# A change to a kernel

A Trainium2 kernel in raw Bass. Each change is traced through the code before it is run; then its result is given, and at the end why.

## The inputs

From the reference program:

~~~python
D_MODEL = 1024
BATCH = 1
SEQ = 256
DEPTH = 2
CTX_LEN = 256
GRID_W = 64
CHUNK = 128
BRANCH_W = 512
N_BRANCH = 3
N_HEADS_RWKV = 8
HEAD_DIM_RWKV = BRANCH_W // N_HEADS_RWKV
DECAY_LORA = 64
AAA_LORA = 64
MV_LORA = 32
GATE_LORA = 128
N_HEADS_RET = 4
HEAD_DIM_RET = BRANCH_W // N_HEADS_RET
N_HEADS_HGRN = 4
HEAD_DIM_HGRN = BRANCH_W // N_HEADS_HGRN
D_FF = 4 * D_MODEL
ROPE_BASE = 10000.0
NORM_EPS = 1e-6
RWKV_LN_EPS = 64e-5
L2_EPS = 1e-12
RWKV_SIZES = (BRANCH_W, BRANCH_W, BRANCH_W, DECAY_LORA, DECAY_LORA, AAA_LORA, AAA_LORA, GATE_LORA)
N_RWKV_IN = 3 * BRANCH_W + 2 * DECAY_LORA + 2 * AAA_LORA + GATE_LORA
N_RET_IN = 4 * BRANCH_W
N_HGRN_IN = 5 * BRANCH_W
N_GATE_IN = N_BRANCH * D_MODEL
N_IN = N_RWKV_IN + N_RET_IN + N_HGRN_IN + N_GATE_IN
kernel_name = 'hybrid_rwkv7_retnet_hgrn2_prefix_dit'
~~~

The reference program's inputs, by name, type and shape:

~~~text
x: float32 [1, 256, 1024]
c: float32 [1, 1024]
ctx: float32 [1, 256, 1024]
c_ctx: float32 [1024]
ada_w: float32 [2, 1024, 6144]
ada_b: float32 [2, 6144]
norm1_w: float32 [2, 1024]
norm2_w: float32 [2, 1024]
w_in: float32 [2, 1024, 9600]
rwkv_mu: float32 [2, 1920]
rwkv_w0: float32 [2, 2, 512]
rwkv_w_up: float32 [2, 2, 64, 512]
rwkv_a0: float32 [2, 2, 512]
rwkv_a_up: float32 [2, 2, 64, 512]
rwkv_g_up: float32 [2, 128, 512]
rwkv_k_k: float32 [2, 512]
rwkv_k_a: float32 [2, 512]
rwkv_r_k: float32 [2, 512]
rwkv_lnx_w: float32 [2, 512]
rwkv_lnx_b: float32 [2, 512]
rwkv_v0: float32 [1, 512]
rwkv_v_down: float32 [1, 1024, 32]
rwkv_v_up: float32 [1, 32, 512]
ret_decay: float32 [2, 2, 4]
hgrn_lb: float32 [2, 2, 512]
hgrn_norm_w: float32 [2, 512]
w_branch: float32 [2, 3, 512, 1024]
w_out: float32 [2, 1024, 1024]
mlp_w1: float32 [2, 1024, 4096]
mlp_w2: float32 [2, 4096, 1024]
final_norm_w: float32 [1024]
~~~

## The kernel

This version passes the check below. Parts that the changes do not touch are left out, as marked.

~~~python
import numpy as np
import concourse.bass as bass
import concourse.mybir as mybir
from contextlib import ExitStack
F32 = mybir.dt.float32
F32R = mybir.dt.float32r
U32 = mybir.dt.uint32
ALU = mybir.AluOpType
ACT = mybir.ActivationFunctionType
P = 128
D = 1024
KT = D // P
N = 512
NC = 256
L = 2
BW = 512
NT = BW // P
C = 64
M = N // C
FF = 4 * D
GRID = 64
# ... lines 22 to 28 stand in the diff
K_STRICT, K_INCL, K_LEV = 512, 640, 768
K_HLEV = 1152
# ... lines 31 to 51 left out
RT_A = 11264
RT_CS, RT_LAG, RT_STRIP = 10240, 14336, 16640
RT_QK, RT_V, RT_O, RT_ROT = 19712, 21760, 23808, 25344
RW_D = [4096, 11776]
RW_SCR, RW_KK, RW_SQ, RW_KS, RW_VT = 19456, 21504, 22016, 22528, 23040
RW_RKV, RW_SMALL, RW_W, RW_VD = 23552, 25088, 26624, 28928
(KR, BT, KTI, LT, TT, ABT, MT, AKT, RR, YK, BTT, KTT, WW) = (
    0, 1024, 1536, 2048, 2560, 3072, 3584, 4096, 4608, 5120, 6144, 6656, 7168)
HG_F, HG_Q, HG_K, HG_A, HG_V, HG_T = 6144, 10240, 14336, 18432, 24576, 26624
# ... lines 61 to 75 stand in the diff
    out += [("ret", l, c, j) for c in range(NT) for j in range(3)]
    out += [("small", l, j) for j in range(3 if l == 0 else 4)]
    out += [("rw", l, c, j) for c in range(NT) for j in (1, 0, 2)]
    out += [("hf", l, h, j) for h in range(4) for j in range(4)]
    return out + [("hi", l, q) for q in range(4)]
def split_order(l):
    out = mixer_order(l)
    for f in range(KT):
        out += [("ga", l, f, b) for b in range(3)] + [("br", l, f, 0), ("br", l, f, 2)]
# ... lines 85 to 88 left out
def schedule_slots():
    out = []
    def ada(*place):
        for what in ADA_AT.get(place, ()):
            if what is not None:
                out.extend(("ada", *what, q) for q in range(4))
    for l in range(L):
        ada("start", l)
        for key in split_order(l):
            out.append(key)
            if key[0] == "ret" and key[3] == 1:
                ada("rk", l, key[2])
# ... lines 101 to 108 stand in the diff
        self.sem, self.name, self.log, self.known, self.n = ctx.enter_context(nc.semaphore(name)), name, log, known, 0
    def step(self, key=None, by=1):
        self.n += by
        if key is not None:
            self.also(key)
        return by
    def also(self, key):
        assert key not in self.log, key
        self.log[key] = (self.name, self.n)
    def at(self, *key):
        if self.known is None:
            return 1
        name, n = self.known[key]
        assert name == self.name, (key, name, self.name)
        return n
# ... lines 124 to 126 left out
        self.loaded, self.held, self.where, self.before = loaded, held, {}, []
# ... lines 128 to 130 left out
        self.before = sorted({self.held[i] for i in range(b, b + self.width) if i in self.held}, key=str)
# ... lines 132 to 136 left out
        drained = [self.known[("drained", *key)] for key in self.before]
# ... lines 138 to 141 left out
def build_program(nc, known, wts, wsm, vec, con, rcon, xin, xscr, vscr, out):
    log = {}
    with ExitStack() as ctx:
        place = {}
        def sb(name, shape, dt=F32):
            t = ctx.enter_context(nc.sbuf_tensor(name, shape, dt))
            place[name] = nc.sbuf_base - 4 * int(np.prod(shape[1:]))
            return t
        ring = sb("weight_ring", [P, RING, SLOT])
        high = sb("weights_high", [P, HIGHS, SLOT], F32R)
        hT = sb("normed", [P, KT, N])
        normed_hi = sb("normed_high", [P, KT, N], F32R)
        vfirst = sb("v_first", [P, NT, N])
# ... lines 155 to 162 stand in the diff
        ring_r = same_place("weight_ring", "weight_ring_parts", [P, RING, SLOT])
# ... lines 164 to 178 left out
        mid_filled, out_filled = counter("mid_filled"), counter("out_filled")
        vec_cond, act_cond = counter("vec_cond"), counter("act_cond")
        vec_norm, act_norm = counter("vec_norm"), counter("act_norm")
        vec_ret, act_ret, pool_ret = counter("vec_ret"), counter("act_ret"), counter("pool_ret")
        vec_rwkv, act_rwkv, pool_rwkv = counter("vec_rwkv"), counter("act_rwkv"), counter("pool_rwkv")
# ... lines 184 to 186 left out
        weights = [counter(f"weights_{i}") for i in range(RING)]
        loaded_vectors, loaded_x = counter("loaded_vectors"), counter("loaded_x")
        loaded_constants = counter("loaded_constants")
        loaded_ret_constants, loaded_small_weights = counter("loaded_ret_constants"), counter("loaded_small_weights")
# ... lines 191 to 206 left out
        split_at = {key: i for i, key in enumerate(splits)}
        def wk(off, n=N):
            return work[:, off:off + n]
# ... lines 210 to 226 left out
        def by_blocks(at, other, b, n, within=1):
# ... lines 228 to 231 left out
            return [(0, 0, NC), (1, NC, N)] if l < L - 1 else [(1, NC, N)]
        def rspan(l):
            s = live(l)
            return s[0][1], s[-1][2]
        def first_query(l):
            lo = rspan(l)[0]
            return lo, N - lo, lo // C
        def ada_steps(rows, what):
# ... lines 240 to 243 left out
        ret_order = [("P", 0), ("R", 0), ("P", 1), ("A", 0), ("R", 1), ("O", 0), ("P", 2), ("A", 1), ("N", 0), ("R", 2),
                     ("O", 1), ("P", 3), ("A", 2), ("N", 1), ("R", 3), ("O", 2), ("A", 3), ("N", 2), ("O", 3), ("N", 3)]
# ... lines 246 to 255 left out
        def _(eng):
            mm = nc.tensor.matmul
            def slot(*key):
                i = slot_at[key]
                eng.wait_ge(weights[i % RING].sem, 16 * (i // RING + 1))
                return ring[:, i % RING, :]
# ... lines 262 to 323 left out
            def norm(l, which):
# ... lines 325 to 331 left out
                mm(ps[:, 0:t1 - t0], ones, work[:, TN + 2560:TN + 2560 + t1 - t0], start=True, stop=True).then_inc(
                    out_filled.sem, out_filled.step(("squares summed", l, which)))
            rows = []
            def modulation(*place):
                for what in ADA_AT.get(place, ()):
                    finished = ada_steps(rows, what)
                    if what is not None:
# ... lines 339 to 350 stand in the diff
                        ps = outb.fill("ada columns", *before)
                        for free in outb.freed():
                            eng.wait_ge(*free)
                        for j in range(4):
                            last = mm(ps[:, 2 * j:2 * j + 2], wk(ROWS2 + P * j, P), kcol(K_SEL, 2), start=True, stop=True)
                        last.then_inc(out_filled.sem, out_filled.step(("ada columns", *before)))
            eng.wait_ge(loaded_vectors.sem, loaded_vectors.at("vectors"))
            eng.wait_ge(act_cond.sem, act_cond.at("cond silu"))
            for l in range(L):
# ... lines 360 to 365 left out
                for what, c in ret_order:
                    qk = RT_QK + 1024 * (c % 2)
                    A = RT_A + 1536 * (c % 2)
# ... lines 369 to 394 left out
                        eng.wait_ge(vec_ret.sem, vec_ret.at("drained", "rA", l, c, 2))
                        eng.wait_ge(act_ret.sem, act_ret.at("drained", "rv tile", l, 3))
# ... lines 397 to 431 left out
                        eng.wait_ge(act_rwkv.sem, act_rwkv.at("drained", "small", l, 3))
# ... lines 433 to 480 left out
                        eng.wait_ge(act_rwkv.sem, act_rwkv.at("drained", "vT", l, c))
# ... lines 482 to 490 left out
                                eng.wait_ge(vec_rwkv.sem, vec_rwkv.at("drained", "l1", l, c, d))
                            else:
                                eng.wait_ge(vec_rwkv.sem, vec_rwkv.at("drained", "dT", l, c, d, j - 1))
# ... lines 494 to 499 left out
                            eng.wait_ge(act_rwkv.sem, act_rwkv.at("drained", "Z", l, c, d, j))
                            if j > 1:
                                eng.wait_ge(vec_rwkv.sem, vec_rwkv.at("drained", "dR", l, c, d, j - 1))
# ... lines 503 to 515 left out
                        eng.wait_ge(vec_rwkv.sem, vec_rwkv.at("drained", "dR", l, c, d, 5))
# ... lines 517 to 522 left out
                        eng.wait_ge(act_rwkv.sem, act_rwkv.at("drained", "uk", l, c, d))
# ... lines 524 to 541 left out
                                    eng.wait_ge(vec_rwkv.sem, vec_rwkv.at("S", l, c, d, i))
                                if i == 1:
                                    eng.wait_ge(vec_rwkv.sem, vec_rwkv.at("drained", "pt", l, c, d))
# ... lines 545 to 559 left out
                                eng.wait_ge(vec_rwkv.sem, vec_rwkv.at("S", l, c, d, i))
# ... lines 561 to 564 left out
                                eng.wait_ge(vec_rwkv.sem, vec_rwkv.at("drained", "rr", l, c, d))
# ... lines 566 to 577 left out
                                last.then_inc(out_filled.sem, out_filled.step(("O", l, c, d)))
# ... lines 579 to 625 left out
                def hout(h):
                    eng.wait_ge(act_hgrn.sem, act_hgrn.at("drained", "hl", l, h, 7))
                    eng.wait_ge(act_hgrn.sem, act_hgrn.at("drained", "hl", l, h, 8))
                    if h == 0:
                        eng.wait_ge(act_hgrn.sem, act_hgrn.at("drained", "hi tile", l, 3))
# ... lines 631 to 633 left out
                    A = HG_A + 1536 * h
# ... lines 635 to 653 left out
                for h in range(4):
# ... lines 655 to 658 left out
                    mm(ps[:, 0:w], ones, wk(HG_T + 512 + 512 * (h % 2))[:, lo:N], start=True, stop=True).then_inc(
                        mid_filled.sem, mid_filled.step(("hN", l, h)))
                t0, t1 = rspan(l)
                eng.wait_ge(act_hgrn.sem, act_hgrn.at("drained", "hf", l, 3, 3))
                for f in range(KT):
                    for b in range(3):
                        gate = split("ga", l, f, b)
                        ps = dense.fill("ga", l, f, b)
                        for free in dense.freed():
                            eng.wait_ge(*free)
# ... lines 669 to 676 stand in the diff
                        ps = dense.fill("br", l, f, b)
# ... lines 678 to 719 left out
        def _(eng):
            tt, ts, stt, cp = (nc.vector.tensor_tensor, nc.vector.tensor_scalar, nc.vector.scalar_tensor_tensor,
# ... lines 722 to 731 left out
                        vec_hgrn.sem, vec_hgrn.step(("drained", "hd", l, h) if half else None))
# ... lines 733 to 786 left out
            def weights_low(upto):
                while split_low[0] < upto:
                    n = split_low[0]
                    split_low[0] += 1
                    i = slot_at[splits[n]]
                    o = slice(0, slot_size(splits[n]))
                    eng.wait_ge(weights[i % RING].sem, 16 * (i // RING + 1))
                    eng.wait_ge(act_split.sem, act_split.at("weights high", n))
                    tt(ring_r[:, i % RING, o], ring[:, i % RING, o], high[:, n % HIGHS, o].bitcast(F32), ALU.subtract).then_inc(
# ... lines 796 to 802 stand in the diff
            t = [dcol(D_TMP + 8 * i, 8) for i in range(4)]
# ... lines 804 to 810 left out
            tt(t[3], t[1], t[2], ALU.add).then_inc(vec_cond.sem, vec_cond.step())
# ... lines 812 to 827 left out
            def modulation(*place):
                for what in ADA_AT.get(place, ()):
                    for l_, a in ada_steps(rows, what):
                        eng.wait_ge(out_filled.sem, out_filled.at("ada columns", l_, a))
                        ps = outb.get("ada columns", l_, a)[:, 0:8].rearrange("p (j s) -> p j s", s=2)
                        bias = pcol(l_, "adab", 4 * a, 4).rearrange("p (j s) -> p j s", s=1).broadcast_to([P, 4, 2])
                        tt(mods[l_][:, 4 * a:4 * a + 4, :], ps, bias, ALU.add).then_inc(vec_cond.sem, vec_cond.step(("drained", "ada columns", l_, a)))
                        eng.wait_ge(vec_cond.sem, vec_cond.n)
# ... lines 836 to 840 left out
            eng.wait_ge(loaded_constants.sem, loaded_constants.at("constants"))
            for l in range(L):
# ... lines 843 to 845 left out
                ts(dcol(D_HMU, 15), pcol(l, "mu", 0, 15), 0.5, None, ALU.mult).then_inc(vec_cond.sem, vec_cond.step())
                eng.wait_ge(vec_cond.sem, vec_cond.n)
                ts(dcol(D_QMU, 15), pcol(l, "mu", 0, 15), 0.25, None, ALU.mult).then_inc(vec_cond.sem, vec_cond.step())
                eng.wait_ge(vec_cond.sem, vec_cond.n)
                ts(dcol(D_OMU, 15), pcol(l, "mu", 0, 15), -1.0, 1.0, ALU.mult, ALU.add).then_inc(vec_cond.sem, vec_cond.step())
                eng.wait_ge(vec_cond.sem, vec_cond.n)
                ts(dcol(D_OMKA, 4), pcol(l, "ka", 0, 4), -1.0, 1.0, ALU.mult, ALU.add).then_inc(vec_cond.sem, vec_cond.step())
                eng.wait_ge(vec_cond.sem, vec_cond.n)
                eng.wait_ge(act_cond.sem, act_cond.at("ret decay exp", l))
                ts(dcol(D_LG, 8), dcol(D_LG, 8), -1.0, None, ALU.mult).then_inc(vec_cond.sem, vec_cond.step(("vectors derived", l)))
# ... lines 856 to 858 left out
                        add_squares(l, 1, k)
# ... lines 860 to 876 stand in the diff
                    if what == "P":
                        weights_low(split_at["ret", l, c, 2] + 1)
                        modulation("rk", l, c)
                    if what == "R":
                        for i, n in enumerate(("rq", "rk")):
                            eng.wait_ge(act_ret.sem, act_ret.at("drained", n, l, c))
                            t0 = lo if n == "rq" else 0
                            rot, x_ = wk(RT_ROT + 1024 * (c % 2) + 512 * i)[:, t0:N], wk(qk + 512 * i)[:, t0:N]
                            tt(rot, rot, wk(RT_CS + 512)[:, t0:N], ALU.mult).then_inc(vec_ret.sem, vec_ret.step())
                            eng.wait_ge(vec_ret.sem, vec_ret.n)
                            tt(x_, x_, wk(RT_CS)[:, t0:N], ALU.mult).then_inc(vec_ret.sem, vec_ret.step())
                            eng.wait_ge(vec_ret.sem, vec_ret.n)
# ... lines 889 to 894 stand in the diff
                            if lo == 0:
                                eng.wait_ge(mid_filled.sem, mid_filled.at("rA", l, c, i))
                                ps = mid.get("rA", l, c, i)
                                tt(wk(A + 512 * i, 256), ps[:, 0:256], wk(S + 128 - 128 * i, 256), ALU.mult).then_inc(vec_ret.sem, vec_ret.step())
                                eng.wait_ge(vec_ret.sem, vec_ret.n)
# ... lines 900 to 903 left out
                            tt(wk(A + 512 * i + 256, 256), ps, wk(S + 384 + 128 - 128 * i, 256),
                                        ALU.mult).then_inc(vec_ret.sem, vec_ret.step())
                            if lo == 0:
                                vec_ret.also(("drained", "rA", l, c, i))
                            elif i == 1:
                                vec_ret.also(("drained", "rA", l, c, 0))
# ... lines 910 to 914 left out
                                        wk(S + 128 - 128 * i, 256), ALU.mult).then_inc(vec_ret.sem, vec_ret.step(("drained", "rA", l, c, 2) if i else None))
# ... lines 916 to 924 left out
                        eng.wait_ge(act_ret.sem, act_ret.at("drained", "rg", l, c))
# ... lines 926 to 928 left out
                def mix(i, dst, key):
# ... lines 930 to 934 left out
                    tt(sides.rearrange("p (r t) -> p r t", t=GRID), grid[:, 1:5, 0:64], grid[:, 1:5, 2:66], ALU.add).then_inc(
# ... lines 936 to 938 left out
                    stt(dst[:, NC:N], sides, dcol(D_QMU + i), dst[:, NC:N], ALU.mult, ALU.add).then_inc(vec_rwkv.sem, vec_rwkv.step())
                    eng.wait_ge(vec_rwkv.sem, vec_rwkv.n)
                    eng.wait_ge(pool_rwkv.sem, pool_rwkv.at("neighbours", l, i))
                    if ctx:
                        stt(dst[:, 0:NC], wk(raw + 654, NC), dcol(D_HMU + i), dst[:, 0:NC], ALU.mult, ALU.add).then_inc(vec_rwkv.sem, vec_rwkv.step())
                        eng.wait_ge(vec_rwkv.sem, vec_rwkv.n)
                    stt(dst[:, NC:N], wk(raw + 654 + NC, NC), dcol(D_QMU + i), dst[:, NC:N], ALU.mult, ALU.add).then_inc(vec_rwkv.sem, vec_rwkv.step(key))
                    eng.wait_ge(vec_rwkv.sem, vec_rwkv.n)
                eng.wait_ge(x_saved.sem, x_saved.at("x saved", l))
                weights_low(split_at["small", l, 2] + 1)
                for j in range(3):
                    mix(12 + j, wk(RW_SMALL + 512 * j), ("mixed", l, 12 + j))
                    weights_low(split_at["small", l, j] + HIGHS + 1)
                if l > 0:
                    weights_low(split_at["small", l, 3] + HIGHS + 1)
                for c in range(NT):
                    r, k = wk(RW_RKV), wk(RW_RKV + 512)
                    vv = vfirst[:, c, :] if l == 0 else wk(RW_RKV + 1024)
                    def decay_sums(d):
# ... lines 958 to 961 left out
                        nc.vector.tensor_tensor_scan(G, msk, sg, 0.0, ALU.mult, ALU.add).then_inc(vec_rwkv.sem, vec_rwkv.step(("decay sums", l, c, d)))
                        eng.wait_ge(vec_rwkv.sem, vec_rwkv.n)
                    mix(4 + c, k, ("mixed", l, 4 + c))
                    ts(wk(RW_KK), k, pcol(l, "kk", c), None, ALU.mult).then_inc(vec_rwkv.sem, vec_rwkv.step(("kk raw", l, c)))
# ... lines 966 to 1000 left out
                    def values():
# ... lines 1002 to 1028 left out
                        tt(chunks(B + ABT, m0=m0), ps[:, m0:, 64:128], over_chunks(kcol(K_INCL + 64 * d, 64), 64, m0), ALU.mult).then_inc(vec_rwkv.sem, vec_rwkv.step(("drained", "gb", l, c, d)))
# ... lines 1030 to 1038 left out
                        tt(chunks(B + AKT, m0=m0), ps[:, m0:, 64:128], over_chunks(kcol(K_INCL + 64 * d, 64), 64, m0), ALU.mult).then_inc(vec_rwkv.sem, vec_rwkv.step(("drained", "gk", l, c, d)))
# ... lines 1040 to 1048 left out
                                    ALU.subtract).then_inc(vec_rwkv.sem, vec_rwkv.step(("drained", "l1", l, c, d)))
# ... lines 1050 to 1057 left out
                                tt(wk(B + o), wk(B + o), mid.get(n, l, c, d, j), ALU.subtract).then_inc(vec_rwkv.sem, vec_rwkv.step(("drained", n, l, c, d, j)))
                                eng.wait_ge(vec_rwkv.sem, vec_rwkv.n)
                        if j == 2:
                            stt(ks, ks, pcol(l, "rk", c), r[:, lo:N], ALU.mult, ALU.mult).then_inc(vec_rwkv.sem, vec_rwkv.step(("bonus terms", l, c)))
# ... lines 1062 to 1073 left out
                                    ALU.add).then_inc(vec_rwkv.sem, vec_rwkv.step(("drained", "pt", l, c, d)))
# ... lines 1075 to 1082 left out
                                        work[:, B + WW + e:B + WW + e + 1], None, ALU.mult).then_inc(vec_rwkv.sem, vec_rwkv.step(("S", l, c, d, i + 1)))
                            eng.wait_ge(vec_rwkv.sem, vec_rwkv.n)
                            vec_rwkv.also(("drained", "dS", l, c, d, i))
                    eng.wait_ge(out_filled.sem, out_filled.at("O", l, c, 0))
                    cp(wk(RW_SCR)[:, lo:N], outb.get("O", l, c, 0)[:, lo:N]).then_inc(vec_rwkv.sem, vec_rwkv.step(("drained", "O", l, c, 0)))
                    eng.wait_ge(vec_rwkv.sem, vec_rwkv.n)
                    eng.wait_ge(out_filled.sem, out_filled.at("O", l, c, 1))
                    tt(wk(RW_SCR)[:, lo:N], wk(RW_SCR)[:, lo:N], outb.get("O", l, c, 1)[:, lo:N], ALU.add).then_inc(vec_rwkv.sem, vec_rwkv.step(("drained", "O", l, c, 1)))
# ... lines 1091 to 1105 left out
                    eng.wait_ge(big_filled.sem, big_filled.at("gate", l, c))
                    tt(wk(Y[0] + 512 * c)[:, lo:N], wk(RW_SCR)[:, lo:N], big.get("gate", l, c)[:, 0:w], ALU.mult).then_inc(vec_rwkv.sem, vec_rwkv.step(("drained", "gate", l, c)))
# ... lines 1108 to 1156 left out
                hgrn_tail(l, 3)
# ... lines 1158 to 1164 stand in the diff
                    tt(merged_lo[:, f, t0:t1], wk(MG + 512 * f)[:, t0:t1], merged_hi[:, f, t0:t1].bitcast(F32), ALU.subtract).then_inc(
                        vec_merge.sem, vec_merge.step(("merged split", l, f)))
                    eng.wait_ge(vec_merge.sem, vec_merge.n)
                for f in range(KT):
                    mg = wk(MG + 512 * f)[:, t0:t1]
                    weights_low(split_at["ga", l, f, 2] + HIGHS)
                    for b in range(3):
                        eng.wait_ge(dense_filled.sem, dense_filled.at("br", l, f, b))
                        eng.wait_ge(act_merge.sem, act_merge.at("drained", "ga", l, f, b))
# ... lines 1174 to 1204 left out
                            vec_mlp.sem, vec_mlp.step(("drained", "m1", l, f)))
# ... lines 1206 to 1219 left out
        def _(eng):
# ... lines 1221 to 1224 left out
            eng.dma_start(kc[:, :], con).then_inc(loaded_constants.sem, loaded_constants.step(("constants",), 16))
# ... lines 1226 to 1231 left out
            def weights_high(upto):
                while split_high[0] < upto:
                    n = split_high[0]
                    split_high[0] += 1
                    i = slot_at[splits[n]]
                    o = slice(0, slot_size(splits[n]))
                    eng.wait_ge(weights[i % RING].sem, 16 * (i // RING + 1))
                    if n >= HIGHS:
                        done = filled_by(splits[n - HIGHS])
                        eng.wait_ge(done.sem, done.at(*last_use(splits[n - HIGHS])))
                    act(high[:, n % HIGHS, o], ring[:, i % RING, o], ACT.Copy).then_inc(
                        act_split.sem, act_split.step(("weights high", n)))
                    eng.wait_ge(act_split.sem, act_split.n)
# ... lines 1245 to 1255 left out
                        eng.wait_ge(vec_merge.sem, vec_merge.at("drained", "ot", l, k))
# ... lines 1257 to 1285 left out
            def modulation(*place):
                for what in ADA_AT.get(place, ()):
                    if what is not None:
                        eng.wait_ge(mid_filled.sem, mid_filled.at("ada", *what))
                        if rows:
                            eng.wait_ge(out_filled.sem, out_filled.at("ada columns", *rows[-1]))
                        rows.append(what)
                        act(wk(ROWS2), mid.get("ada", *what), ACT.Copy).then_inc(
                            act_cond.sem, act_cond.step(("drained", "ada", *what)))
                        eng.wait_ge(act_cond.sem, act_cond.n)
# ... lines 1296 to 1305 left out
            for l in range(L):
# ... lines 1307 to 1321 left out
                for i in range(4):
                    act(wk(RT_V + 512 * i), dense.get("rv tile", l, i), ACT.Copy).then_inc(act_ret.sem, act_ret.step(("drained", "rv tile", l, i)))
                    eng.wait_ge(act_ret.sem, act_ret.n)
                for what, c in ret_order:
                    qk = RT_QK + 1024 * (c % 2)
                    if what == "P":
                        for i, n in enumerate(("rq", "rk")):
                            eng.wait_ge(dense_filled.sem, dense_filled.at(n, l, c))
                            t0 = lo if n == "rq" else 0
                            if c >= 2:
                                eng.wait_ge(vec_ret.sem, vec_ret.at("roped", l, c - 2))
                                eng.wait_ge(mid_filled.sem, mid_filled.at("rA", l, c - 2, 2))
                            act(wk(qk + 512 * i)[:, t0:N], dense.get(n, l, c)[:, 0:N - t0], ACT.Copy).then_inc(act_ret.sem, act_ret.step())
                            eng.wait_ge(act_ret.sem, act_ret.n)
                            for to, at, o in halves_swapped(c, i):
                                act(work[to, o + t0:o + N], dense.get(n, l, c)[at, 0:N - t0], ACT.Copy).then_inc(
                                    act_ret.sem, act_ret.step(("drained", n, l, c) if to.start else None))
                                eng.wait_ge(act_ret.sem, act_ret.n)
                            weights_high(split_at["ret", l, c, i] + HIGHS + 1)
                        if c == 0:
                            eng.wait_ge(loaded_ret_constants.sem, loaded_ret_constants.at("ret constants", l))
                            lg = lambda dd, h: dcol(D_LG + 4 * dd + h)
                            for h in range(4):
                                S, E = RT_STRIP + 768 * h, RT_A + 768 * h
                                act(wk(S, 384), wk(RT_LAG, 384), ACT.Exp, scale=lg(0, h)).then_inc(act_ret.sem, act_ret.step())
                                eng.wait_ge(act_ret.sem, act_ret.n)
                                act(wk(E, 384), wk(RT_LAG + 384, 384), ACT.Exp, scale=lg(1, h)).then_inc(act_ret.sem, act_ret.step())
                                eng.wait_ge(act_ret.sem, act_ret.n)
                                act(wk(S + 384, 384), wk(RT_LAG + 1536, 384), ACT.Exp, scale=lg(0, h)).then_inc(act_ret.sem, act_ret.step())
                                eng.wait_ge(act_ret.sem, act_ret.n)
                                act(wk(E + 384, 384), wk(RT_LAG + 1920, 384), ACT.Exp, scale=lg(1, h)).then_inc(act_ret.sem, act_ret.step(("strip exps", l, h)))
                                eng.wait_ge(act_ret.sem, act_ret.n)
                        modulation("rk", l, c)
                        eng.wait_ge(dense_filled.sem, dense_filled.at("rg", l, c))
                        act(wk(Y[YR] + 512 * c)[:, lo:N], dense.get("rg", l, c)[:, 0:w], ACT.Silu).then_inc(act_ret.sem, act_ret.step(("drained", "rg", l, c)))
                        tables(LOG_EXP)
                        eng.wait_ge(act_ret.sem, act_ret.n)
                        weights_high(split_at["ret", l, c, 2] + HIGHS + 1)
                    if what == "N":
# ... lines 1361 to 1367 stand in the diff
                    t0 = 0 if wants_context(l, i) else lo
# ... lines 1369 to 1377 left out
                    act_rwkv.also(("own part", l, i))
# ... lines 1379 to 1381 left out
                eng.wait_ge(pool_rwkv.sem, pool_rwkv.at("pads rwkv", l, -1))
                for j in range(3):
                    eng.wait_ge(big_filled.sem, big_filled.at("small", l, j))
                    raw(12 + j, wk(RW_SMALL + 512 * j), big.get("small", l, j), ("drained", "small", l, j))
                    weights_high(split_at["small", l, j] + HIGHS + 1)
                if l > 0:
                    eng.wait_ge(big_filled.sem, big_filled.at("small", l, 3))
                    act(work[0:32, RW_VD:RW_VD + N], big.get("small", l, 3)[0:32, :], ACT.Copy).then_inc(act_rwkv.sem, act_rwkv.step(("drained", "small", l, 3)))
                    eng.wait_ge(act_rwkv.sem, act_rwkv.n)
                    weights_high(split_at["small", l, 3] + HIGHS + 1)
                eng.wait_ge(vec_rwkv.sem, vec_rwkv.at("mixed", l, 12))
                act(wk(RW_SMALL), wk(RW_SMALL), ACT.Tanh).then_inc(act_rwkv.sem, act_rwkv.step())
                eng.wait_ge(act_rwkv.sem, act_rwkv.n)
                eng.wait_ge(vec_rwkv.sem, vec_rwkv.at("mixed", l, 14))
                act(wk(RW_SMALL + 1024)[:, lo:N], wk(RW_SMALL + 1024)[:, lo:N], ACT.Sigmoid).then_inc(act_rwkv.sem, act_rwkv.step(("small ready", l)))
                eng.wait_ge(act_rwkv.sem, act_rwkv.n)
                for c in range(NT):
# ... lines 1399 to 1453 left out
                    for j in range(1, 6):
# ... lines 1455 to 1461 left out
                        if j > 3:
                            weights_high(split_at["rw", l, c, 2] + j - 2)
# ... lines 1464 to 1468 left out
                    weights_high(split_at["rw", l, c, 2] + 4)
                    eng.wait_ge(big_filled.sem, big_filled.at("var", l, c))
# ... lines 1471 to 1477 stand in the diff
                    if what == "P" and i == 1 and h[0] == 4:
                        weights_high(split_at["hi", l, h[1]] + HIGHS + 1)
# ... lines 1480 to 1484 left out
                    elif what == "P" and i == 1:
# ... lines 1486 to 1511 left out
                        weights_high(split_at["hf", l, h, dd] + HIGHS + 1)
                    elif what == "S" and i < 8:
                        j = i
                        if j < 7:
# ... lines 1516 to 1518 left out
                                eng.wait_ge(mid_filled.sem, mid_filled.at("hl", l, h, j - 2))
# ... lines 1520 to 1525 stand in the diff
                                by_blocks(HG_K + 512 * h + lo, 2048 + b, b, w), ACT.Copy).then_inc(
                                    act_hgrn.sem, act_hgrn.step(("level keys", l, h, j)))
                            eng.wait_ge(act_hgrn.sem, act_hgrn.n)
                    elif what == "S":
                        j = i - 1
                        A = HG_A + 1536 * h
                        eng.wait_ge(mid_filled.sem, mid_filled.at("hl", l, h, j))
                        ps = mid.get("hl", l, h, j)
                        if j == 7:
                            for i, o in enumerate((128, 512, 1152, 1280)):
                                if i < lo // P:
                                    continue
                                act(wk(A + o, P), ps[:, P * i:P * i + P], ACT.Copy).then_inc(act_hgrn.sem, act_hgrn.step(("drained", "hl", l, h, 7) if i == 3 else None))
# ... lines 1539 to 1558 left out
                for f in range(KT):
                    for b in range(3):
                        i = 3 * f + b
                        eng.wait_ge(dense_filled.sem, dense_filled.at("ga", l, f, b))
                        if i >= 3:
                            eng.wait_ge(vec_merge.sem, vec_merge.at("drained", "br", l, (i - 3) // 3, (i - 3) % 3))
                        act(work[:, MG_T + 512 * (i % 3):MG_T + 512 * (i % 3) + n],
                                     dense.get("ga", l, f, b)[:, 0:n], ACT.Sigmoid).then_inc(act_merge.sem, act_merge.step(("drained", "ga", l, f, b)))
                        eng.wait_ge(act_merge.sem, act_merge.n)
                        if i == 3 * KT - 1:
# ... lines 1569 to 1576 stand in the diff
                    weights_high(split_at["br", l, f, 2] + HIGHS)
                merged_high(KT - 1)
# ... lines 1579 to 1599 left out
        def _(eng):
            tt = nc.gpsimd.tensor_tensor
            eng.wait_ge(loaded_constants.sem, loaded_constants.at("constants"))
            for l in range(L):
# ... lines 1604 to 1621 left out
                def neighbours(i):
                    eng.wait_ge(act_rwkv.sem, act_rwkv.at("raw", l, i))
                    S = RW_SCR + 654
# ... lines 1625 to 1716 left out
        def _(eng):
            for i, key in enumerate(slots):
# ... lines 1719 to 1723 left out
                eng.dma_start(ring[:, i % RING, 0:n], wts[i][:, 0:n]).then_inc(weights[i % RING].sem, weights[i % RING].step(None, 16))
# ... lines 1725 to 1731 left out
def slot_size(key):
# ... lines 1733 to 1739 stand in the diff
def wsm_up(work, wcol):
    return work[0:32, RW_W + 1792 + wcol.start:RW_W + 1792 + wcol.stop]
# ... lines 1742 to 1753 left out
def scores_diag(work, h):
    A = HG_A + 1536 * h
# ... lines 1756 to 1758 left out
def constants():
# ... lines 1760 to 1787 left out
def lay_out(inp):
# ... lines 1789 to 1792 left out
    rw = np.cumsum([0, BW, BW, BW, 128, 128, 128])
# ... lines 1794 to 1828 left out
    small = np.zeros((L, P, 2304), np.float32)
# ... lines 1830 to 1849 left out
    cond = np.stack([inp["c_ctx"], inp["c"][0]])
# ... lines 1851 to 1874 left out
~~~

## The check

Each version is built for the chip and then run in the instruction-level simulator with its race detector on. The run must end, and the outputs must be finite and agree with the reference within bounds. A version can fail by a data race, a semaphore race, a deadlock, NaN or inf, wrong values, a read of memory that it has not written, or a refusal by the build. The simulator fills memory that was never written with NaN and refuses most reads of bytes that still belong to an earlier tile.

## Change 1, to the kernel above

~~~diff
--- before.py
+++ after.py
@@ -22,7 +22,7 @@
 ROWS = (N - NC) // GRID
 SLOT = KT * P
 RING = 6
-HIGHS = 3
+HIGHS = 4
 AHEAD = 3
 DECAY = float(np.exp(-0.5))
 K_ID, K_ONE, K_BONE = 0, 128, 256
@@ -61,15 +61,15 @@
 GATE_HI, MG_HI, MG, Y_HI, MG_T = 6144, 10240, 14336, 18432, 24576
 HID_HI, HID_LO, NORMED_HI, HID_T = 0, 10240, 14336, 18432
 WORK = 29440
+COND = RW_W + 1536
 ROWS2 = 28928
 ADA_AT = {
     ("start", 0): [(0, 0), (0, 1), (0, 2), (0, 3), None],
-    ("rk", 0, 0): [(0, 4)], ("rk", 0, 1): [(0, 5)], ("rk", 0, 2): [(0, 6)],
-    ("kk", 0, 0): [(0, 7)], ("values", 0, 0): [(0, 8)], ("level1", 0, 0): [(0, 9)], ("level3", 0, 0): [(0, 10)],
-    ("kk", 0, 1): [(0, 11)], ("values", 0, 1): [(1, 0)], ("level1", 0, 1): [(1, 1)], ("level3", 0, 1): [(1, 2)],
-    ("kk", 0, 2): [(1, 3)], ("values", 0, 2): [(1, 4)], ("level1", 0, 2): [(1, 5)], ("level3", 0, 2): [(1, 6)],
-    ("kk", 0, 3): [(1, 7)], ("values", 0, 3): [(1, 8)], ("level1", 0, 3): [(1, 9)], ("level3", 0, 3): [(1, 10)],
-    ("out", 0): [(1, 11), None],
+    ("rk", 0, 0): [(0, 4)], ("rk", 0, 1): [(0, 5)], ("rk", 0, 2): [(0, 6)], ("rk", 0, 3): [(0, 7)],
+    ("kk", 0, 0): [(0, 8)], ("values", 0, 0): [(0, 9)], ("level1", 0, 0): [(0, 10)], ("level3", 0, 0): [(0, 11)],
+    ("kk", 0, 1): [(1, 0)], ("values", 0, 1): [(1, 1)], ("level1", 0, 1): [(1, 2)], ("level3", 0, 1): [(1, 3)],
+    ("kk", 0, 2): [(1, 4)], ("values", 0, 2): [(1, 5)], ("level1", 0, 2): [(1, 6)], ("level3", 0, 2): [(1, 7)],
+    ("kk", 0, 3): [(1, 8)], ("values", 0, 3): [(1, 9)], ("level1", 0, 3): [(1, 10)], ("level3", 0, 3): [(1, 11), None],
 }
 def mixer_order(l):
     out = [("rv", l, q) for q in range(4)]
@@ -101,8 +101,6 @@
             if key[0] == "rw" and key[3] == 2:
                 for name in ("kk", "values", "level1", "level3"):
                     ada(name, l, key[2])
-            if key == ("ga", l, 0, 2):
-                ada("out", l)
     return out
 class Steps:
     def __init__(self, ctx, nc, name, log, known):
@@ -155,8 +153,8 @@
         kc = sb("constants", [P, NCONST])
         par = sb("vectors", [P, NPAR])
         der = sb("derived", [P, NDER])
-        cond = sb("condition_columns", [P, KT * 32])
         work = sb("work", [P, WORK])
+        cond = work[:, COND:COND + 32 * KT]
         psum = ctx.enter_context(nc.psum_tensor("psum", [P, 4096], F32))
         def same_place(of, name, shape, at=0):
             return nc.alloc_sbuf_tensor_at(name, shape, F32R, offset=place[of] + 4 * at)
@@ -339,12 +337,14 @@
                         ps = mid.fill("ada", *what)
                         for free in mid.freed():
                             eng.wait_ge(*free)
-                        s = [slot("ada", *what, q) for q in range(4)]
-                        for k in range(KT):
-                            g = 32 * (k % 4)
-                            last = mm(ps[g:g + 32, :], cond[:, 32 * k:32 * k + 32], s[k // 2][:, BW * (k % 2):BW * (k % 2) + BW],
-                                      start=(k < 4), stop=(k >= 4))
-                        last.then_inc(mid_filled.sem, mid_filled.step(("ada", *what)))
+                        for q in range(4):
+                            s = slot("ada", *what, q)
+                            for k in (2 * q, 2 * q + 1):
+                                g = 32 * (k % 4)
+                                last = mm(ps[g:g + 32, :], cond[:, 32 * k:32 * k + 32], s[:, BW * (k % 2):BW * (k % 2) + BW],
+                                          start=(k < 4), stop=(k >= 4))
+                            last.then_inc(mid_filled.sem, mid_filled.step(("ada", *what, q)))
+                        mid_filled.also(("ada", *what))
                     for before in finished:
                         eng.wait_ge(loaded_constants.sem, loaded_constants.at("constants"))
                         eng.wait_ge(act_cond.sem, act_cond.at("drained", "ada", *before))
@@ -669,8 +669,6 @@
                         for k in range(KT):
                             last = rounded(ps[:, 0:w], gate, (normed_hi[:, k, t0:t1], hT_r[:, k, t0:t1]), k, k == 0, k == KT - 1)
                         last.then_inc(dense_filled.sem, dense_filled.step(("ga", l, f, b)))
-                    if f == 0:
-                        modulation("out", l)
                     for b in range(3):
                         if b != 1:
                             branch = split("br", l, f, b)
@@ -796,7 +794,7 @@
                         vec_split.sem, vec_split.step(("weights split", n)))
                     eng.wait_ge(vec_split.sem, vec_split.n)
             split_low = [0]
-            nc.vector.memset(cond[:, :], 0.0).then_inc(vec_cond.sem, vec_cond.step(("columns clear",)))
+            nc.vector.memset(cond, 0.0).then_inc(vec_cond.sem, vec_cond.step(("columns clear",)))
             eng.wait_ge(vec_cond.sem, vec_cond.n)
             eng.wait_ge(loaded_vectors.sem, loaded_vectors.at("vectors"))
             lbs = [pcol(l, "lb", 0, 8) for l in range(L)]
@@ -860,17 +858,6 @@
                 weights_low(split_at["rv", l, 2])
                 tail(l, 1)
                 weights_low(split_at["ret", l, 0, 1] + 1)
-                for h in range(4):
-                    S = RT_STRIP + 768 * h
-                    eng.wait_ge(act_ret.sem, act_ret.at("strip exps", l, h))
-                    tt(wk(S, 384), wk(S, 384), wk(RT_LAG + 768, 384), ALU.mult).then_inc(vec_ret.sem, vec_ret.step())
-                    eng.wait_ge(vec_ret.sem, vec_ret.n)
-                    tt(wk(RT_A + 768 * h, 384), wk(RT_A + 768 * h, 384), wk(RT_LAG + 1152, 384), ALU.mult).then_inc(vec_ret.sem, vec_ret.step())
-                    eng.wait_ge(vec_ret.sem, vec_ret.n)
-                    tt(wk(S, 768), wk(S, 768), wk(RT_A + 768 * h, 768), ALU.add).then_inc(vec_ret.sem, vec_ret.step())
-                    eng.wait_ge(vec_ret.sem, vec_ret.n)
-                    ts(wk(S, 768), wk(S, 768), float(P) ** -0.5, None, ALU.mult).then_inc(vec_ret.sem, vec_ret.step(("strip", l, h)))
-                    eng.wait_ge(vec_ret.sem, vec_ret.n)
                 for what, c in ret_order:
                     qk = RT_QK + 1024 * (c % 2)
                     A = RT_A + 1536 * (c % 2)
@@ -889,6 +876,18 @@
                             tt(x_, x_, rot, ALU.add).then_inc(vec_ret.sem, vec_ret.step(("roped", l, c) if i else None))
                             eng.wait_ge(vec_ret.sem, vec_ret.n)
                             weights_low(split_at["ret", l, c, i] + HIGHS + 1)
+                    if (what, c) == ("A", 0):
+                        for h in range(4):
+                            S = RT_STRIP + 768 * h
+                            eng.wait_ge(act_ret.sem, act_ret.at("strip exps", l, h))
+                            tt(wk(S, 384), wk(S, 384), wk(RT_LAG + 768, 384), ALU.mult).then_inc(vec_ret.sem, vec_ret.step())
+                            eng.wait_ge(vec_ret.sem, vec_ret.n)
+                            tt(wk(RT_A + 768 * h, 384), wk(RT_A + 768 * h, 384), wk(RT_LAG + 1152, 384), ALU.mult).then_inc(vec_ret.sem, vec_ret.step())
+                            eng.wait_ge(vec_ret.sem, vec_ret.n)
+                            tt(wk(S, 768), wk(S, 768), wk(RT_A + 768 * h, 768), ALU.add).then_inc(vec_ret.sem, vec_ret.step())
+                            eng.wait_ge(vec_ret.sem, vec_ret.n)
+                            ts(wk(S, 768), wk(S, 768), float(P) ** -0.5, None, ALU.mult).then_inc(vec_ret.sem, vec_ret.step(("strip", l, h)))
+                            eng.wait_ge(vec_ret.sem, vec_ret.n)
                     if what == "A":
                         S = RT_STRIP + 768 * c
                         for i in range(2):
@@ -1158,7 +1157,6 @@
                 for b in range(3):
                     for k in range(NT):
                         branch_low(b, k)
-                modulation("out", l)
                 norm_scale(l, D_WS2, 32, "n2")
                 def merged_low(f):
                     eng.wait_ge(act_merge.sem, act_merge.at("merged high", l, f))
@@ -1361,7 +1359,8 @@
                         eng.wait_ge(dense_filled.sem, dense_filled.at("rN", l, c))
                         rsqrt(act_ret, wk(RT_O + 1024)[:, lo:N], dense.get("rN", l, c)[:, 0:w], 1.0 / P, "rms", ("ret rms", l, c), ("drained", "rN", l, c))
                 eng.wait_ge(vec_ret.sem, vec_ret.at("ret y", l, 3))
-                eng.dma_start(wk(RW_W, 2304), wsm[l]).then_inc(loaded_small_weights.sem, loaded_small_weights.step(("small weights", l), 16))
+                n = 1536 if l == 0 else 2304
+                eng.dma_start(wk(RW_W, n), wsm[l][:, 0:n]).then_inc(loaded_small_weights.sem, loaded_small_weights.step(("small weights", l), 16))
                 def raw(i, dst, ps, key):
                     if i != 12:
                         eng.wait_ge(vec_rwkv.sem, vec_rwkv.at("mixed", l, last_mixed[0]))
@@ -1471,7 +1470,7 @@
                     rsqrt(act_rwkv, wk(RW_SCR + 1024)[:, lo:N], big.get("var", l, c)[:, 0:w], 1.0 / 64, "ln", ("rwkv rms", l, c),
                           ("drained", "var", l, c))
                     tables(SIGMOID)
-                eng.wait_ge(vec_rwkv.sem, vec_rwkv.at("drained", "gate", l, 3))
+                eng.wait_ge(vec_rwkv.sem, vec_rwkv.at("drained", "O", l, 3, 1))
                 if l == 0:
                     eng.dma_start(vscr, vfirst[:, :, :]).then_inc(v_saved.sem, v_saved.step(("v first saved",), 16))
                 for what, h, i in hgrn_order():
@@ -1520,6 +1519,8 @@
                             elif h > 1:
                                 eng.wait_ge(mid_filled.sem, mid_filled.at("hl", l, h - 2, 6 - j))
                             b = 1 << j
+                            if h == 0 and j == 0:
+                                eng.wait_ge(vec_rwkv.sem, vec_rwkv.at("drained", "gate", l, 3))
                             if l == 0 and h == 0 and j == 0:
                                 eng.wait_ge(v_saved.sem, v_saved.at("v first saved"))
                             act(key_mix[:, h % 2, j % 2, lo:N].rearrange("p (n s b) -> p n s b", s=2, b=b),
@@ -1569,8 +1570,6 @@
                             tables(LOG_EXP)
                             eng.dma_start(work[:, X:X + KT * N], xscr).then_inc(x_back.sem, x_back.step(("x back", l), 16))
                         weights_high(split_at["ga", l, f, b] + HIGHS)
-                    if f == 0:
-                        modulation("out", l)
                     weights_high(split_at["br", l, f, 2] + HIGHS - 1)
                     if f > 0:
                         merged_high(f - 1)
@@ -1733,7 +1732,7 @@
     return NT * P if key[0] == "br" and key[3] == 2 else SLOT
 def last_use(key):
     kind, l, *i = key
-    return {"ada": lambda: ("ada", l, i[0]), "ret": lambda: (("rq", "rk", "rg")[i[1]], l, i[0]), "rv": lambda: ("rv", l, *i),
+    return {"ada": lambda: ("ada", l, *i), "ret": lambda: (("rq", "rk", "rg")[i[1]], l, i[0]), "rv": lambda: ("rv", l, *i),
             "small": lambda: ("small", l, *i), "rw": lambda: ("rkv", l, *i), "hi": lambda: ("hi", l, *i),
             "hf": lambda: ("hf", l, *i), "ga": lambda: ("ga", l, *i), "br": lambda: ("br", l, i[0], i[1] or 1),
             "out": lambda: ("ot", l, *i), "m1": lambda: ("m1", l, *i), "m2": lambda: ("m2", l, *i)}[kind]()
~~~

### Trace

1. The hunks, in order.
- `HIGHS` 3 to 4: `high` becomes [128, 4, 1024]. All `+ HIGHS` lookaheads grow by one.
- `COND = RW_W + 1536`. `ADA_AT` gains `("rk", 0, 3)` and loses `("out", 0)`.
- `schedule_slots` and the three `modulation("out", l)` calls (PE, vector, scalar) drop the out place.
- `cond` becomes a view of `work`.
- PE `ada` matmuls count per quarter q, and `last_use` for ada follows.
- `memset(cond, 0.0)`.
- The vector strip block moves from before `ret_order` to ("A", 0).
- The small-weight DMA is 1536 wide for l = 0.
- The scalar wait before HGRN becomes ("drained", "O", l, 3, 1), with the gate wait moved to the first level-key copy.

2. Space. `high` grows by 4096 bytes and `cond` gives back 256 * 4 = 1024, so the net growth is 3072. Ring 24576, high 16384, normed 16384, normed_high 16384, v_first 8192 and work 117760 make 199680 of the about 212,800 usable. `NCONST`, `NPAR`, `NDER` and some lines are unseen, so the total cannot be formed.

3. Does anything overwrite `cond` while it is live? `COND` is 26624 + 1536 = 28160, ending at 28416. The l = 0 DMA covers 26624 to 28160. `RT_ROT` ends at 25344 + 2048 = 27392. `ROWS2` starts at 28928, and `wsm_up` starts at 28416. For l = 1 the full 2304 columns arrive after (1, 11), the last ada, which PE takes at ("level3", 0, 3). The placement of `TN` is left out. The printed ranges show no overlap with `cond` while it is live.

4. Ada bookkeeping. The places hold (0,4) to (0,7), (0,8) to (0,11), then (1,0) to (1,11), with no gap. In the group matmuls k = 0..3 have `start` on g = 0, 32, 64, 96, and k = 4..7 accumulate in the same quadrants. The Trainium skill's PSUM page makes the written-bits clearing per bank and quadrant, so splitting by q changes no accumulation. `mid_filled.also(("ada", *what))` records the count of q = 3. Each quarter has its own key. Sound.

5. Strip move. The scalar engine writes E at 11264 + 768*h, up to 14336. The vector engine reads it at ("A", 0), before it writes `A` = 11264 there, and waits on `("strip exps", l, h)`. R,0 touches `RT_CS`, `RT_QK` and `RT_ROT` only. Data order holds.

6. Now the lookahead. Does any engine wait for a slot whose release needs that same engine? The schedule at l = 0 holds seven slots per c: ret c0, ret c1, four ada, ret c2. With ret00 at s:
   - ret01 s+1, ada(0,4) s+2..5, ret02 s+6
   - ret10 s+7, ret11 s+8, ada(0,5) s+9..12, ret12 s+13
   - ret20 s+14, ret21 s+15, ada(0,6) s+16..19, ret22 s+20
   - ret30 s+21, ret31 s+22, ada(0,7) s+23..26, ret32 s+27

   A ring position of six is refilled for slot i once slot i-6 has been used.

7. First trip, scalar P,0. At i = 0, `weights_high(split_at["ret", l, c, i] + HIGHS + 1)` goes through ret11, slot s+8, which needs s+2. That is ada(0,4) q = 0, which the per-q counting releases. At i = 1 it goes through ret12, slot s+13, which needs s+7, the rq matmul of c = 1. PE needs the low part of ret10 for it. The vector engine makes that part in R,0 at i = 0 (through ret11), now that it no longer stops for the strips first. This trip has no cycle in the printed lines.

8. Middle trip, scalar P,1, i = 1: through ret22, slot s+20, needing s+14, rq of c = 2. Its low part comes from vector R,1 at i = 0, through ret21. PE passes A,0, R,1 and O,0 on the way to P,2. The scalar engine has not yet drained ada(0,5) from `mid`, since `modulation("rk", l, c)` follows the i loop, so PE needs enough `mid` banks for three rA fills. That count is left out. Open, but not needed below.

9. Scalar P,2, i = 1. `upto` is split_at[ret21] + 5, which covers ret21, ret22, ret30, ret31 and ret32. Ret32 sits at s+27, because `("rk", 0, 3)` now puts four ada slots before it. `eng.wait_ge(weights[i % RING].sem, 16 * (i // RING + 1))` therefore waits for a load that needs s+21 used: the rq matmul of ret30, in PE's P,3.
   Before the change, `HIGHS` = 3 stopped at ret31, s+22, needing s+16, an ada slot that PE reaches in P,2.

10. Can PE run rq of c = 3? It needs both parts of ret30. The high part is made at the end of scalar P,1: split_at[ret12] + 5 goes through ret30. For the low part the printed vector calls are:
   - R,1 i = 1: split_at[ret11] + 5, through ret22.
   - P,2: split_at[ret22] + 1, through ret22.
   - R,2 i = 0: split_at[ret20] + 5, through ret31, the first that covers ret30.

   So PE's P,3 needs vector R,2.

11. Can the vector engine reach R,2? `ret_order` has ("P", 2), ("A", 1), ("N", 0), ("R", 2). In N,0 the normalised retention output needs the reciprocal RMS, which the scalar engine writes by `rsqrt(act_ret, wk(RT_O + 1024)..., ("ret rms", l, c), ...)` under `what == "N"`. The scalar engine reaches N,0 only after P,2, where it stands in step 9. The vector's own wait for "ret rms" lies in the left-out lines near its printed `("drained", "rg", l, c)` wait. The value must be consumed to form ("ret y", l, c).
   The cycle: scalar P,2 waits for slot s+27; the load waits for PE rq(3); PE waits for the low part of ret30 in vector R,2; vector N,0 waits for ret rms 0 from scalar N,0, behind scalar P,2. The Trainium skill's PSUM page gives the scalar and vector queues as strict FIFO, so neither passes its own wait.

12. HGRN hunk. The scalar engine now starts after ("drained", "O", l, 3, 1), while the vector's gate product still reads `RW_SCR` at 19456. The gate wait stands before the first level-key copy. The earlier HGRN writes are partly left out. `HG_Q`, `HG_K` and `HG_F` end at 18432, below 19456, while `HG_A` + h*1536 spans that address and is filled later. No fault is shown here.

13. Weighing. The space total and the `mid` bank count stay open, as do the unseen lines around the vector's N stage. The circular wait at scalar P,2, i = 1 follows from slot arithmetic and holds on any schedule, provided vector N,0 takes its RMS from the scalar engine and no unseen line makes ret30's low part sooner. It comes early, in layer 0's retention and before the HGRN hunk. The forecast is a deadlock.

Verdict before the run: it deadlocks (chance of passing: 24 in 100).

### Result

The version failed with a data race.

~~~text
RaceCondition: Single-core race (core 0)
READ(work) without proper synchronization with prior op WRITE(work) that updates loaded_ret_constants to 16, but this READ only waited on loaded_ret_constants >= 0. The prior op is SDMA packets on HWDGE queue of Activation (qActDynamicHW) engines 0,1,2,3,4,5,6,7,8,9,10,11,12,13,14,15 (#4 on engine 0).
Prior Instruction I-24344 : ACT DMACopy wait:S[vec_norm]>=15 out=[dt.float32@work_set+10240:[[29440, 128], [1, 1024]]] in=[dt.float32@in_ret_constants_set:[[3328, 128], [1, 1024]]] queue=qActDynamicHW mode=Copy oob_is_err=True cce_op=AluOpType.bypass single_packet=False ant_dge_precooked=True  update:S[loaded_ret_constants]+=16
Current Instruction I-18605 : DVE TensorTensor wait:S[act_ret]>=7 out=[dt.float32@work_set+25344:[[29440, 128], [1, 512]]] in=[dt.float32@work_set+25344:[[29440, 128], [1, 512]], dt.float32@work_set+10752:[[29440, 128], [1, 512]]] op=AluOpType.mult  update:S[vec_ret]++1
~~~

## Trying a fix

The message is a missing wait. ACT's DMA fills work+10240, `RT_CS`, and raises `loaded_ret_constants`. DVE's rope product in R,0 reads `wk(RT_CS + 512)` at 10752 after only `act_ret` >= 7: four rv tiles and three rq copies. ACT waits for the constants later, before the strip exps. The strip block's "strip exps" wait passed that on; moving it to ("A", 0) lost it. R,0 needs its own wait; ACT has already issued the load.

Steps 9 to 11 stand behind the race. `HIGHS` = 4 also lets ACT at small 2 of layer 0 ask for ("rw", 0, 1, 1), past sixteen ada slots, before it can serve the levels. `HIGHS` returns to 3. Even then the last call of P,2 reaches ret32, so it must stop at ret31.

~~~diff
--- before.py
+++ after.py
@@ -23,5 +23,5 @@
 SLOT = KT * P
 RING = 6
-HIGHS = 4
+HIGHS = 3
 AHEAD = 3
 DECAY = float(np.exp(-0.5))
@@ -869,4 +869,6 @@
                             eng.wait_ge(act_ret.sem, act_ret.at("drained", n, l, c))
                             t0 = lo if n == "rq" else 0
+                            if c == 0 and i == 0:
+                                eng.wait_ge(loaded_ret_constants.sem, loaded_ret_constants.at("ret constants", l))
                             rot, x_ = wk(RT_ROT + 1024 * (c % 2) + 512 * i)[:, t0:N], wk(qk + 512 * i)[:, t0:N]
                             tt(rot, rot, wk(RT_CS + 512)[:, t0:N], ALU.mult).then_inc(vec_ret.sem, vec_ret.step())
@@ -1355,5 +1357,5 @@
                         tables(LOG_EXP)
                         eng.wait_ge(act_ret.sem, act_ret.n)
-                        weights_high(split_at["ret", l, c, 2] + HIGHS + 1)
+                        weights_high(split_at["ret", l, c, 2] + HIGHS + (0 if (l, c) == (0, 2) else 1))
                     if what == "N":
                         eng.wait_ge(dense_filled.sem, dense_filled.at("rN", l, c))
~~~

The vector engine now waits for the full constants load before its first use of `RT_CS`. With three high slots, scalar P,2 stops at ret31, slot s+22, whose release is ada(0,6) q = 0. Ret32 is then split in P,3, after rq of c = 3 frees s+21. Small 2 stops at the last rw tile of c = 0. Open are left-out readers around `cond`, and the earlier HGRN start, where another ordering may have been lost with the gate wait. Chance of passing: 58 in 100.

The patched version passed the check.

The run confirms that the race is gone; the patched version was not run on a chip. The added wait cures it. No run tested the other two hunks alone, so the deadlocks named in the try stay unproven. The stop at ret31 rests on left-out lines of the vector's N stage, as step 11 does, and the one at small 2 rests on left-out lines of the levels. `HIGHS = 3` gives up the change's fourth high slot; the end of P,2 gives up splitting ret32 early. The other hunks of the change stand.

## Why change 1 failed

The deciding rule, from the Trainium skill's DMA page, is that only a DMA's full count shows that its data has landed. Before the change, the strip block stood ahead of `ret_order`, and its wait for "strip exps" carried the scalar's later wait for the constants over to the vector engine. On a chip the multiply could take old bytes, so the outputs could be wrong there; no run on a chip shows whether timing hides it.

The trace in hindsight. The forecast named the wrong failure. Step 5 failed: "R,0 touches `RT_CS`, `RT_QK` and `RT_ROT` only. Data order holds." It checked the strips for overwriting, but never asked who fills `RT_CS` or which wait covered that fill. The removed lines contained a wait on "strip exps", and the printed ("R", 0) lines wait only for "drained" keys and, outside the weight splits, for the vector engine's own counts. That showed the gap.

The slot arithmetic of steps 6 to 9 recounts correctly. The deadlock of steps 9 to 11 was never run: the race was reported first, and the patched version shortens both lookaheads that could meet it. Likely the cycle was real too. Step 9 left out the second lookahead, at the end of P,2, which with `HIGHS` = 4 runs one entry past ret32, to the first "small" slot. The trace also left out the lookahead at small 2, which crosses the sixteen ada slots behind the "rw" tiles of c = 0.

To carry over. When a block is moved later on an engine, list the waits it contained and what each implied through other engines; then check every instruction it now follows for bytes that a DMA or another engine writes or reads and that only those waits covered.
